# A change to a kernel

A Trainium2 kernel in raw Bass. Each change is traced through the code before it is run; then its result is given, and at the end why.

## The inputs

From the reference program:

~~~python
D_MODEL = 1024
BATCH = 1
SEQ = 512
DEPTH = 1
HEAD_DIM = 64
N_HEADS_A = 8
N_HEADS_B = 8
N_HEADS = N_HEADS_A + N_HEADS_B
D_A = N_HEADS_A * HEAD_DIM
D_B = N_HEADS_B * HEAD_DIM
D_MIX = D_A + D_B
N_IDX_HEADS = 4
IDX_DIM = 64
TOPK_MAX = 256
DIL_PATTERNS = ((128, 1), (512, 4), (2048, 16))
BLOCK = 128
N_BUCKETS = 32
MAX_DISTANCE = 128
EPS = 1e-6
SPLITS = (D_A, D_A, D_A, D_A, N_IDX_HEADS * IDX_DIM, IDX_DIM, N_IDX_HEADS, D_B, D_B, D_B, D_B)
D_IN = sum(SPLITS)
N_HEADS_2 = 8
N_KV = 2
GROUP = N_HEADS_2 // N_KV
ROT_DIM = HEAD_DIM // 4
ROPE_THETA = 500000.0
CMP_BLOCK = 32
CMP_STRIDE = 16
CMP_HIDDEN = 4 * HEAD_DIM
SEL_BLOCK = 64
SEL_TOPK = 16
WINDOW = 512
Q_BLOCK = 128
N_NSA_BRANCHES = 3
ATTN_WIDTH = N_HEADS_2 * HEAD_DIM
KV_WIDTH = N_KV * HEAD_DIM
POOL_WIDTH = 512
POOL_WINDOWS = (2, 4, 8, 16)
POOL_GROUP = POOL_WIDTH // len(POOL_WINDOWS)
D_FF = 4 * D_MODEL
IN_WIDTH = sum(IN_SIZES)
NEG_INF = -1e30
FORCE_SCORE = 1e4
_drawn_inputs = setup_inputs
def setup_inputs(seed=0):
    out = dict(first_inputs(seed))
    for name, value in second_inputs(seed + 1).items():
        if name != "x":
            out[name + "_2"] = value
    return out
def setup_inputs(seed=0):
    import zlib
    import numpy as np
    out = dict(_drawn_inputs(seed))
    spreads = {}
    factors = {'norm_gain': 5.57,
     'rel_bias': 6.114,
     'q_norm_a': 8.0,
     'k_norm_a': 8.0,
     'q_norm_b': 8.0,
     'k_norm_b': 8.0,
     'cmp_pe_k_2': 64.0,
     'cmp_pe_v_2': 64.0,
     'norm_mix_2': 8.0,
     'cmp_k_w1_2': 8.0,
     'cmp_k_w2_2': 8.0,
     'cmp_v_w1_2': 8.0,
     'cmp_v_w2_2': 8.0,
     'w_branch_attn_2': 8.0,
     'pool_scale_2': 25.301,
     'norm_mlp_2': 37.083}
    for name, (base, spread) in spreads.items():
        noise = np.random.default_rng([zlib.crc32(name.encode()), seed]).standard_normal(out[name].shape)
        drawn = base * np.exp(spread * noise) if base else spread * noise
        out[name] = __import__('jax').numpy.asarray(drawn.astype(out[name].dtype))
    for name, factor in factors.items():
        out[name] = (out[name] * factor).astype(out[name].dtype)
    return out
~~~

## The kernel

This version passes the check below. Parts that the changes do not touch are left out, as marked.

~~~python
from contextlib import ExitStack
import numpy as np
import concourse.bass as bass
from concourse import mybir
F32 = mybir.dt.float32
F32R = mybir.dt.float32r
ALU = mybir.AluOpType
ACT = mybir.ActivationFunctionType
AX = mybir.AxisListType
P = 128
S = 512
D = 1024
NT = S // P
KC = D // P
HD = 64
NH = 8
# ... lines 17 to 46 left out
UNIT = 1024
FIRST = IDX_HEADS * HD + HD + IDX_HEADS
RAW_UNITS, HI_UNITS = 5, 4
# ... lines 50 to 87 left out
def weight_groups(w):
    def cols(a, c, n, at=0, width=512):
        return (at, n, width, a[:, c:c + n].rearrange("(k p) n -> p k n", p=P))
# ... lines 91 to 94 left out
HEADED = ("kb", "qb", "vb", "ka", "qa", "va")
# ... lines 96 to 113 left out
    branch = [[(4 * P * n, 4 * P, P, w[a][:, P * e:P * (e + 1)].rearrange("(k p) n -> p k n", p=P))
               for n, a in enumerate(("w_branch_attn_2", "w_branch_pool_2"))] for e in range(KC)]
    return units, branch
def build(nc, w, out):
    groups = weight_groups(w)
    number = {name: n for n, (name, _) in enumerate(groups)}
    units, branch = weight_units(w)
    unit_of = {(name, k): u for u, (name, k, _, _) in enumerate(units)}
    U2 = unit_of[("kv2", 0)]
    sums_kept = nc.dram_tensor("sums_kept", (NP, P, PAIR), F32).ap()
    x_kept = nc.dram_tensor("x_kept", (NT, P, D), F32).ap()
    copies = nc.dram_tensor("bias_copies", (COPIES, 2 * NH, VEC), F32).ap()
    steps1 = [(i, br, 2 * c + r) for br in ("b", "a") for c in range(4) for i in range(NT) for r in range(2)]
    steps2 = [(i, br, 2 * m + r) for i in range(NT) for m in range(NH // 2) for br in ("s", "w") for r in range(2)]
    combos = [t for t, (i, br, h) in enumerate(steps1) if br == "a" and i > 0]
    NS = len(steps1)
# ... lines 130 to 136 stand in the diff
    filled = {tile: t for t, tile, k in fill1 if k == KC - 1}
    LOW1 = {1: unit_of[("zb", 3)], **{filled[tile] + 2: unit_of[tile] + HI_UNITS for tile in FILL1 if unit_of[tile] + HI_UNITS < U2}}
    SILU_STEP = [filled[FILL1[2 * n + 1]] for n in range(4)]
    WO = [(0, 0, 2), (0, 2, 2), (0, 4, 1), (0, 5, 1), (0, 6, 1), (0, 7, 1)] + [(1, k, 1) for k in (4, 5, 6, 7, 0, 1, 2, 3)]
    WO_HIGH = {46: 0, 48: 1, 50: 2, 53: 3, 55: 4, 59: 5, 61: 6, 63: 7}
    MIXED = [4, 5, 6, 7, 0, 1, 2, 3]
    ROW_AT = {58: ((0, 0),), 60: ((0, 1),), 62: ((0, 2),), 64: ((0, 4), (0, 5)), 66: ((0, 3), (1, 0))}
    ROUNDS = TOPK // 8 * (NT - 1)
    GB_HIGH = {9 * n + 7: unit_of[("gb", 6 + n)] for n in range(2)}
    BRANCH_HIGH = {59: 0, 62: 1}
    A1 = [("qi", 0), ("qi", 1), ("ki", 0)]
    LAST_ORDER = {g: (2, 3, 1, 0) if g == "va" else range(NT) for g in HEADED}
    A1 += [(g, i) for g in HEADED for i in LAST_ORDER[g]]
    A1_DENSE = len(A1)
    A1 += FILL1
    A2 = [(g, i) for g in ("kv2", "kwvg", "q2") for i in range(NT)]
# ... lines 153 to 161 left out
    AT = {tile: n for n, tile in enumerate(A1 + A2 + A3)}
# ... lines 163 to 178 left out
    with ExitStack() as ctx:
# ... lines 180 to 183 left out
        bank = [ctx.enter_context(nc.psum_tensor(f"bank{b}", [P, 512], F32)) for b in range(8)]
# ... lines 185 to 199 left out
        def region(n, at=None):
# ... lines 201 to 204 left out
        qk1 = region(2 * 4 * 4 * S).rearrange("p (b c m s) -> p b c m s", b=2, c=4, m=4)
        v1_at = used[0]
        v1 = {g: region(NT * 512).rearrange("p (i n) -> p i n", i=NT) for g in ("vb", "va")}
# ... lines 208 to 212 left out
        spans = {1: slice(0, 256), 2: slice(256, 640), 3: slice(640, 1152)}
# ... lines 214 to 228 left out
        probsT1 = [xflat[:, at0 + 2048:at0 + 2560], consts[:, C_STRIP:C_STRIP + S]]
        raws = logits1
        squared = [probsT1[0], junk[:, 0:512]]
# ... lines 232 to 279 left out
        h_tmp = {"h2": [qk1[:, 1, 3, m, :] for m in (0, 3)], "h3": ptmp}
        h_hi = half("h_hi", KC * S, ("hT", 0))
        h_lo = half("h_lo", KC * S, ("wring", (RAW_UNITS + HI_UNITS) * UNIT))
# ... lines 283 to 321 left out
        Q_HI, Q_LO, K_HI, K_LO = range(4)
        OUTS, MIX_HI, MIX_LO = Q_HI, Q_LO, K_HI
        mix_place = lambda k: (0, k - 4) if k >= 4 else (1, k)
        def wo_raw(n, k, count=1):
            if n == 0:
                return v1["vb"][:, k:k + count, :] if k < 4 else qk1[:, 0, k - 4:k - 4 + count, K_LO, :]
            return strips[:, k:k + count, :] if k < 4 else qk1[:, 0, k - 4:k - 4 + count, OUTS, :]
        def wo_low_of(n, k, count=1):
            if n == 0:
                return vb_half[:, k:k + count, :] if k < 4 else qk1_half[:, 0, k - 4:k - 4 + count, K_LO, :]
            return st_half[:, k:k + count, :] if k < 4 else qk1_half[:, 0, k - 4:k - 4 + count, OUTS, :]
        def wo_high_of(n, k, count=1):
            if n == 1 and k < 4:
                return sp_half[:, k:k + count, :]
            if n == 1:
                return za_half[:, k - 4:k - 3, :] if k < 6 else qk1_half[:, 1, 2:3, (K_LO, OUTS)[k % 2], :]
            return zb_half[:, k:k + count, :] if k < 4 else qk1_half[:, 1, (k - 4) // 2:(k - 4) // 2 + 1, (K_LO, OUTS)[k % 2], :]
# ... lines 339 to 349 left out
        f_at = (("arena", 26720), ("hT", 0), ("hT", 2 * D), ("arena", 24672), ("arena", 27744))
        f_low_at = (("wring", 12288), ("hT", D), ("hT", 3 * D), ("arena", 24672 + D), ("junk", 0))
        f_hi = [half(f"f_hi{n}", D, at) for n, at in enumerate(f_at)]
        f_lo = [half(f"f_lo{n}", D, at) for n, at in enumerate(f_low_at)]
        f_sum = [wring[:, 12288:12288 + D], hT[:, D:2 * D], hT[:, 3 * D:4 * D], arena[:, 24672 + D:24672 + 2 * D], junk[:, 0:D]]
        f_place = lambda m: 4 if m == 1 else m % 4
        pair_place = lambda m: (m + 2) % PAIR_PLACES
        pair_raw = lambda m: wring[:, PAIR * pair_place(m):PAIR * (pair_place(m) + 1)]
        sum_raw = [(wring[:, SLOT + PAIR * n:SLOT + PAIR * n + D], wring[:, SLOT + PAIR * n + D:SLOT + PAIR * (n + 1)]) for n in range(2)]
        sum_raw += [(junk[:, 0:D], arena[:, 27744:27744 + D])]
        f1_at = (2 * SLOT, 2 * SLOT + PAIR, 0, PAIR)
        def f1_half(h):
            return wring[:, f1_at[h % 4]:f1_at[h % 4] + PAIR].rearrange("p (k n) -> p k n", k=KC)
        def f1_cols(h):
            return w["w_ff1_2"][:, 2 * P * h:2 * P * (h + 1)].rearrange("(k p) n -> p k n", p=P)
        sum_out = [wring[:, 12288:12288 + D], arena[:, 26720:26720 + D]]
# ... lines 366 to 373 stand in the diff
            return bank[2 + u % 2][:, at:at + (i + 1) * P]
        ident = consts[:, C_ID:C_ID + P]
        strip0 = consts[:, C_STRIP:C_STRIP + S]
        ss = stats[:, 0:12]
        rs = stats[:, 12:24]
        wi = stats[:, 88:104].rearrange("p (i h) -> p i h", i=NT)
        wiT = region(S, zT_at + 4 * S)[HD:HD + IDX_HEADS, :]
        diag = [region(P, zT_at + P * i) for i in range(NT)]
        ones = region(P, zT_at + P * NT)
        rs_row = [xflat[:, at0 + 2560:at0 + 2944], stats[:, 284:412]]
        assert at0 + 2944 == NT * D
        top8 = stats[:, 104:112]
        squares_sum = stats[:, 24:56]
        head_norm = stats[:, 56:88]
        den = stats[:, 112:112 + NS]
        negm = stats[:, 176:176 + NS]
# ... lines 390 to 429 left out
        a_full = sem("a_full")
        a_free = sem("a_free")
# ... lines 432 to 447 left out
        s_full = sem("s_full")
        l_done = sem("l_done")
        e_done = sem("e_done")
        pv_done = sem("pv_done")
        o_free = sem("o_free")
# ... lines 453 to 524 left out
        def slot(name, width=512):
            s = number[name] % RING
            return wring[:, s * SLOT:(s + 1) * SLOT].rearrange("p (k n) -> p k n", n=width)
# ... lines 528 to 535 left out
        def unit_free(u):
# ... lines 537 to 539 left out
            return a_full, AT[(name, LAST_ORDER[name][3] if name in HEADED else k)] + 1
        def raw_unit(u):
            return wring[:, UNIT * (u % RAW_UNITS):UNIT * (u % RAW_UNITS) + unit_cols(u)]
        def unit_cols(u):
            width = units[u][2]
            return 2 * width if units[u][0] in NATS else KC * width
        block = ctx.enter_context(nc.Block())
        @block.sync
        def _(sp):
            def load_unit(u):
                if u >= RAW_UNITS:
                    sp.wait_ge(*unit_free(u - RAW_UNITS))
                _, _, width, parts = units[u]
                for at, cols, view in parts:
                    sp.dma_start(raw_unit(u).rearrange("p (k n) -> p k n", n=width)[:, :, at:at + cols], view)\
                        .then_inc(unit_in[u % RAW_UNITS], 16)
            def load_branch(e):
# ... lines 557 to 559 left out
                for at, cols, width, view in branch[e]:
                    dst = wring[:, branch_at[e % 3] + at:branch_at[e % 3] + at + cols]
                    sp.dma_start(dst.rearrange("p (k n) -> p k n", n=width), view).then_inc(branch_in[e % 3], 16)
# ... lines 563 to 579 left out
            for u in range(RAW_UNITS, U2):
                load_unit(u)
                c = u - unit_of[("za", 0)]
                if c >= 0:
                    sp.wait_ge(l_done, NH * (c + 1))
# ... lines 585 to 593 left out
            sp.wait_ge(l_done, HALF + 2 * NH)
            sp.wait_ge(combo_done, combos.index(HALF + 2 * NH + 2))
            sp.dma_start(wo_raw(1, 0, 4), wo[:, 0:4, 512:D]).then_inc(wo_in[2], 16)
            for n, (name, parts) in enumerate(groups):
# ... lines 598 to 602 left out
                for at, cols, width, view in parts:
                    sp.dma_start(slot(name, width)[:, :, at:at + cols], view).then_inc(w_in[n % RING], 16)
# ... lines 605 to 641 left out
            def load_pair(j):
                if j < 2:
                    sp.wait_ge(*last_use("w2o1"))
                elif j == 2:
# ... lines 646 to 684 left out
                        continue
                    sp.wait_ge((y_done, y_scaled)[n], order + 1)
                    sp.dma_start(out[0, i * P:(i + 1) * P, 512 * n:512 * (n + 1)], x[:, i, 512 * n:512 * (n + 1)]).then_inc(out_done, 16)
            sp.wait_ge(out_done, 32 * NT)
        def unit_arrived(eng, u):
            eng.wait_ge(unit_in[u % RAW_UNITS], 16 * sum(len(units[m][3]) for m in range(u % RAW_UNITS, u + 1, RAW_UNITS)))
        def pair_arrived(eng, m):
            eng.wait_ge(piece_in[pair_place(m)], 16 + sum(48 if n < NP else 16 for n in range(m % PAIR_PLACES, m + 1, PAIR_PLACES)))
        def arrived(eng, name):
            n = number[name]
            total = sum(len(g[1]) for g in groups[n % RING:n + 1:RING])
            eng.wait_ge(w_in[n % RING], 16 * total)
        @block.tensor
        def _(pe):
            mm = nc.tensor.matmul
# ... lines 700 to 707 stand in the diff
                    pe.wait_ge(t_free, n - 1)
                return bank[4 + n % 2]
            def three(b, weights, cols, act, rows, weights_first, start, stop):
                (w_high, w_low), (a_high, a_low) = weights, act
                for n, (wt, a) in enumerate(((w_high, a_high), (w_high, a_low), (w_low, a_high))):
                    lhs, rhs = wt[:, cols], a[:, rows]
                    if not weights_first:
                        lhs, rhs = rhs, lhs
                    last = mm(b, lhs, rhs, start=(start and n == 0), stop=(stop and n == 2))
                return last
            def unit(u):
                return u_hi[u % HI_UNITS], u_lo[u % RAW_UNITS]
            def nat_unit(name, k, width=512, tiles=range(NT), behind=None):
                u = unit_of[(name, k)]
                pe.wait_ge(u_lo_done, u + 1)
                for i in tiles:
                    if k == 0:
                        if name == "kb":
                            if i < 3:
                                pe.wait_ge(a_free, i + 1)
                        elif name == "kv2":
                            pe.wait_ge(h_lo_done, halves("h2", i, 1) + 1)
                            pe.wait_ge(r_free, R_BRANCH - NT + i + 1)
                        else:
                            pe.wait_ge(a_free, AT[(NATS[NATS.index(name) - 1], i)] + 1)
                    for c in range(2):
                        last = three(bank[i][:, 0:width], unit(u), slice(c * width, (c + 1) * width), (h_hi, h_lo),
                                     slice((2 * k + c) * S + i * P, (2 * k + c) * S + (i + 1) * P), False,
                                     2 * k + c == 0, 2 * k + c == KC - 1)
                    if k == 3:
                        last.then_inc(a_full, 1)
                    elif i == tiles[-1] and NT - 1 in tiles:
                        last.then_inc(nat_used, 1)
                    if behind is not None:
                        behind(k, i)
            def t_unit(name, e, chunks=range(KC), width=P):
                u = unit_of[(name, e)]
# ... lines 745 to 752 stand in the diff
            def h_transposes(name, xn, base, tiles=range(NT)):
                for i in tiles:
                    pe.wait_ge(xn_done, base - NT + i + 1)
                    for c in range(2):
                        b = t_bank((name, i, c))
                        for k in range(4):
                            last = nc.tensor.transpose(b[:, k * P:(k + 1) * P],
                                                       xn[:, i % 2, (4 * c + k) * P:(4 * c + k + 1) * P], ident)
                        last.then_inc(t_full, 1)
            def turn_heads(g, i):
                pe.wait_ge(headed_done, NT * ("kb", "qb", "ka", "qa").index(g) + i + 1)
                b = t_bank(("qk", g, i))
                for c in range(4):
                    last = nc.tensor.transpose(b[:, c * P:(c + 1) * P], raws[i][:, c * P:(c + 1) * P], ident)
                last.then_inc(t_full, 1)
# ... lines 768 to 771 left out
            for _ in range(12):
                mm(bank[3][:, 0:P], ones, ones, start=True, stop=True)
            for k in range(KC):
                if k == 0:
                    pe.wait_ge(first_hi_done, 1)
                    pe.wait_ge(h_hi_done, 1)
                    for m, width in enumerate((P, P, HD + IDX_HEADS)):
                        mm(bank[m][0:width, :], first_hi[:, 0, m * P:m * P + width], h_hi[:, 0:S], start=True, stop=False)
                    pe.wait_ge(first_lo_done, 1)
                    for m, width in enumerate((P, P, HD + IDX_HEADS)):
                        mm(bank[m][0:width, :], first_lo[:, 0, m * P:m * P + width], h_hi[:, 0:S], start=False, stop=False)
                    pe.wait_ge(h_lo_done, 1)
                    for m, width in enumerate((P, P, HD + IDX_HEADS)):
                        mm(bank[m][0:width, :], first_hi[:, 0, m * P:m * P + width], h_lo[:, 0:S], start=False, stop=False)
# ... lines 786 to 788 left out
                for m, width in enumerate((P, P, HD + IDX_HEADS)):
                    cols = slice(m * P, m * P + width)
                    last = three(bank[m][0:width, :], (first_hi[:, k, :], first_lo[:, k, :]), cols, (h_hi, h_lo),
                                 slice(k * S, (k + 1) * S), True, False, k == KC - 1)
# ... lines 793 to 795 left out
            mm(bank[6][0:2 * NH, 0:512], table_sb, bucket_sb[:, 0:512], start=True, stop=True)
            mm(bank[7][0:2 * NH, 0:P], table_sb, bucket_sb[:, 512:VEC], start=True, stop=True).then_inc(vec_full, 1)
# ... lines 798 to 800 left out
            for i in range(NT):
                last = mm(b[:, i * P:(i + 1) * P], ones, diag[i], start=True, stop=True)
            last.then_inc(t_full, 1)
            rows = lambda h: slice((h % 2) * HD, (h % 2) * HD + HD)
            def index_products(i, c):
# ... lines 806 to 812 left out
                for n, (q, k) in enumerate(((qi_hi, ki_hi), (qi_hi, ki_lo), (qi_lo, ki_hi))):
                    for h in range(2):
                        last = mm(bank[6 + h][:, 0:(i + 1) * P], q[rows(h), c, i * P:(i + 1) * P],
# ... lines 816 to 818 left out
            def index_weights():
                pe.wait_ge(a_free, AT[("ki", 0)] + 1)
# ... lines 821 to 839 left out
            pe.wait_ge(a_free, AT[("va", 3)] + 1)
            def pair1(t, done):
                for n, (q, k) in enumerate(((Q_HI, K_HI), (Q_HI, K_LO), (Q_LO, K_HI))):
                    for u in (t, t + 1):
                        i, br, h = steps1[u]
                        m = "ba".index(br)
                        last = mm(score_of1(u), qk1_half[rows(h), m, h // 2, q, i * P:(i + 1) * P],
                                  qk1_half[rows(h), m, h // 2, k, 0:(i + 1) * P], start=(n == 0), stop=(n == 2))
                if done:
                    last.then_inc(s_full, done)
            def turn1(u):
                pe.wait_ge(e_done, u + 1)
                b = t_bank(("pt", u))
                for j in range(steps1[u][0] + 1):
                    last = nc.tensor.transpose(b[:, j * P:(j + 1) * P], logits1[u % 4][:, j * P:(j + 1) * P], ident)
                last.then_inc(t_full, 1)
            def value1(u):
# ... lines 857 to 866 stand in the diff
                pe.wait_ge(o_free, o + 1)
                b = t_bank(("mx", o))
                for i in range(NT):
                    last = nc.tensor.transpose(b[:, i * P:(i + 1) * P], qk1[:, o // 4, o % 4, OUTS, i * P:(i + 1) * P], ident)
                last.then_inc(t_full, 1)
            def product1(b, i, n, j):
                k = MIXED[j]
                at, c = mix_place(k)
                return three(b, (wo_high_of(n, k)[:, 0, :], wo_low_of(n, k)[:, 0, :]), slice(0, 512),
                             (qk1_half[:, at, c, MIX_HI, :], qk1_half[:, at, c, MIX_LO, :]), slice(i * P, (i + 1) * P),
                             False, j == 0, j == KC - 1)
            def row1(n, j):
                k = MIXED[j]
                if j == 0:
                    pe.wait_ge(a_free, A1_END)
                pe.wait_ge(mixed_lo_done, j + 1)
                pe.wait_ge(wo_lo_done, [m for m, (half, c, count) in enumerate(WO) if half == n and c <= k < c + count][0] + 1)
                return product1(bank[n][:, :], 0, n, j)
            def first_row():
                row1(1, 1)
                mixed_transposes(NS // NH - 1)
                row1(0, 6)
                row1(1, 2)
                row1(0, 7).then_inc(r_full, 1)
                for j in range(3, KC):
                    last = row1(1, j)
                last.then_inc(r_full, 1)
            pe.wait_ge(t_free, TT[("qk", "qb", 3)] + 1)
            pe.wait_ge(rel_free, IDX_HEADS * (NT - 1))
            for t in range(0, NS + 4, 2):
# ... lines 897 to 908 stand in the diff
                for n, j in ROW_AT.get(t, ()):
                    row1(n, j)
                if t % NH == 2 and t >= 18:
                    mixed_transposes((t - 18) // NH)
                for n in range(2):
                    if 2 <= t < NS + 2:
                        turn1(t - 2 + n)
                    if 4 <= t:
                        value1(t - 4 + n)
            def residual(r0, ready, product, then, first_row=None):
                for i in range(NT):
                    if i == 0 and first_row is not None:
                        first_row()
                        continue
                    for n in range(2):
                        middle = n == 1 and i == 1 and first_row is not None
# ... lines 925 to 948 left out
            pe.wait_ge(a_free, AT[("kwvg", NT - 1)] + 1)
# ... lines 950 to 960 left out
            for m, name in enumerate(("ck", "cv")):
                pe.wait_ge(ckv_in[m], 16 * 8)
                b = a_bank((("hidk", "hidv")[m], 0))
                for c in range(2):
                    for j in range(16):
                        last = mm(b[:, 64 * c:64 * c + G2 * NC], ckv[name][:, j, c * P:(c + 1) * P],
# ... lines 967 to 979 left out
            pe.wait_ge(a_free, AT[("hidv", 0)] + 1)
            b = a_bank(("kcmp", 0))
            for g in range(G2):
                for m in range(2):
                    last = mm(b[0:NC, g * HD:(g + 1) * HD], hidk[:, m, g, 0:NC], ccw[:, 0, m, :], start=(m == 0), stop=(m == 1))
            last.then_inc(a_full, 1)
            b = a_bank(("vcmp", 0))
            for g in range(G2):
                for m in range(2):
                    last = mm(b[:, g * HD:(g + 1) * HD], hidv[:, m, g, :, :].rearrange("p r c -> p (r c)"), ccw[:, 1, m, :],
                              start=(m == 0), stop=(m == 1))
            last.then_inc(a_full, 1)
            for e in range(4, 8):
# ... lines 993 to 1001 left out
                three(a_bank(("pm", e - 4))[:, :], (poolw_hi, poolw_lo), slice((e - 4) * P, (e - 3) * P), (uT_hi, uT_lo),
                      slice((e - 4) * S, (e - 3) * S), True, True, True).then_inc(a_full, 1)
# ... lines 1004 to 1006 left out
            for i in range(NT):
                for m in range(NH // 2):
                    at = (i % 2 * NH + 2 * m) * NCP
                    k = slice(m // 2 * 2 * NCP, (m // 2 + 1) * 2 * NCP)
                    for s, (q, kc) in enumerate(((q2T_hi, kcT_hi), (q2T_hi, kcT_lo), (q2T_lo, kcT_hi))):
                        last = mm(bank[6 + i // 2][:, at:at + 2 * NCP], q[:, m, i * P:(i + 1) * P], kc[:, k], start=(s == 0), stop=(s == 2))
# ... lines 1013 to 1024 left out
            pe.wait_ge(a_free, AT[("vcmp", 0)] + 1)
            pe.wait_ge(t_free, TT[("ec", 1)] + 1)
            ec_by_group = ecT.rearrange("p (i g s) -> p i g s", i=NT, g=G2)
            for c in range(4):
                if c >= 2:
                    pe.wait_ge(co_free, c - 1)
                mm(bank[6 + c % 2][:, :], vdiag[:, c // 2, c % 2 * P:(c % 2 + 1) * P], ec_by_group[:, :, c // 2, :],
                   start=True, stop=True).then_inc(co_full, 1)
            def pair2(t, done):
                for n, (q, k) in enumerate(((q2T_hi, kT2_hi), (q2T_hi, kT2_lo), (q2T_lo, kT2_hi))):
                    for u in (t, t + 1):
                        i, br, h = steps2[u]
                        m = G2 * "sw".index(br) + h // GROUP
                        last = mm(score_of2(u), q[rows(h), h // 2, i * P:(i + 1) * P],
# ... lines 1039 to 1047 left out
            def value2(t):
# ... lines 1049 to 1054 left out
                if t % NH == 0:
                    pe.wait_ge(o_free, NS // NH + o - 1)
                for j in range(i + 1):
                    for part in (pt_hi, pt_lo):
                        last = mm(bank[6 + o % 2][:, at:at + 256], v2_both[:, "sw".index(br), j, h // GROUP, :, :].rearrange("p m d -> p (m d)"),
# ... lines 1060 to 1063 left out
            def branch_product(at, chunks=range(4)):
# ... lines 1065 to 1069 left out
                for k in chunks:
                    last = three(bank[(2 * NT + at) % 4][:, :], (br_hi[e % 3], br_lo[e % 3]), slice((4 * n + k) * P, (4 * n + k + 1) * P),
                                 act, slice(k * S, (k + 1) * S), True, k == 0, k == 3)
                if chunks[-1] == 3:
                    last.then_inc(r_full, 1)
            for t in range(0, NS + 6, 2):
                if t < NS:
                    grouped = steps2[t][0] <= 1
                    if not grouped or t % 4 == 0:
                        pe.wait_ge(l_done, NS + t)
                    if not grouped:
                        pair2(t, 2)
                    elif t % 4 == 0:
# ... lines 1083 to 1091 left out
                if t == NS:
                    pe.wait_ge(a_free, A2_END)
# ... lines 1094 to 1110 left out
            def product2(b, i, n, k):
                if i == 0 and n == 0:
                    pe.wait_ge(m_lo_done, k + 1)
                return three(b, (w2o_hi[n], w2o_lo[n]), slice(k * 512, (k + 1) * 512), (m_hi[k], m_lo[k]),
                             slice(i * P, (i + 1) * P), False, k == 0, k == KC - 1)
# ... lines 1116 to 1118 left out
            def ff_tile(c, first, end):
                for k in range(KC):
                    last = three(bank[AT[("ff", c)] % 2][:, first:end], (w_hi[ring3(c)], w_lo[ring3(c)]), slice(k * P, (k + 1) * P),
                                 (h_hi, h3_lo), slice(k * S + first, k * S + end), True, k == 0, k == KC - 1)
# ... lines 1123 to 1139 left out
            pe.wait_ge(a_free, A2_END + NF - 2)
            def product(m, t, b, tokens, cols, start, stop, low=0):
                w = (s_hi[m % 4], s_lo[pair_place(m)])
                f = (f_hi[f_place(m)], f_lo[f_place(m)])
                token = slice(tokens + t * P, tokens + (t + 1) * P)
                high, lows = slice(cols, cols + S), slice(low + cols, low + cols + S)
                mm(b, f[0][:, token], w[0][:, high], start=start, stop=False)
                mm(b, f[1][:, token], w[0][:, high], start=False, stop=False)
                return mm(b, f[0][:, token], w[1][:, lows], start=False, stop=stop)
# ... lines 1149 to 1154 left out
            for m in range(NP - 2):
                pe.wait_ge(f_lo_done, m + 1)
                for q in range(4):
                    if m == 0 and q == 3:
                        pe.wait_ge(a_free, A2_END + NF)
# ... lines 1160 to 1194 left out
        def _(act):
# ... lines 1196 to 1200 left out
            def take(tile):
                n = AT[tile]
# ... lines 1203 to 1208 left out
                elif kind == "ki":
# ... lines 1210 to 1212 left out
                elif kind in ("va", "vb"):
                    last = run(v1[kind][:, i, :], b[:, :], ACT.Copy, scale=rs[:, i:i + 1])
                elif kind in ("kb", "qb", "ka", "qa"):
# ... lines 1216 to 1222 left out
                elif kind == "kv2":
# ... lines 1224 to 1227 left out
                elif kind == "kwvg":
# ... lines 1229 to 1231 left out
                elif kind == "q2":
                    last = run(q2[:, i * 512:(i + 1) * 512], b[:, :], ACT.Copy)
                elif kind == "pool":
                    last = run(uT[:, i, :], b[:, :], ACT.Copy)
                elif kind == "hidk":
                    for c in range(2):
                        last = run(hidk[:, c, :, 0:NC], b[:, 64 * c:64 * c + G2 * NC].rearrange("p (g c) -> p g c", g=G2), ACT.Gelu_apprx_tanh)
                elif kind == "hidv":
# ... lines 1240 to 1243 left out
                elif kind == "kcmp":
                    src = b[0:NC, 0:G2 * HD].rearrange("p (g d) -> p g d", g=G2).unsqueeze(2).to_broadcast([NC, G2, 2, HD])
                    last = run(kcn[0:NC, :, :, :], src, ACT.Copy)
                elif kind == "vcmp":
                    for r in range(4):
                        rows = slice(NCP * r, NCP * r + NCP)
                        last = run(vdiag[rows, :, r * HD:(r + 1) * HD], b[rows, 0:G2 * HD].rearrange("p (g d) -> p g d", g=G2), ACT.Copy)
                elif kind == "gb" and i >= 2:
                    last = run(gbT[:, i, :], b[:, :], ACT.Copy)
                elif kind in ("ga", "gb"):
                    last = run((gaT if kind == "ga" else gbT)[:, i, :], b[:, :], ACT.Sigmoid)
                elif kind == "pm":
# ... lines 1256 to 1258 left out
                elif kind == "ff":
# ... lines 1260 to 1262 left out
                last.then_inc(a_free, 1)
            def exps(t, steps, base, dens, logits):
                act.wait_ge(l_done, base + t + 1)
# ... lines 1266 to 1302 left out
            def input_high(name, i):
                for c in range(2):
                    act.wait_ge(t_free, TT[(name, i, c)] + 1)
                    run(h_hi[:, :].rearrange("p (k s) -> p k s", k=KC)[:, 4 * c:4 * c + 4, i * P:(i + 1) * P],
# ... lines 1307 to 1314 left out
            for k in range(KC):
# ... lines 1316 to 1319 left out
                run(h_hi[:, k * S:(k + 1) * S], first[:, k, 0:S], ACT.Copy, scale=small[:, V_G1 + k:V_G1 + k + 1]).then_inc(h_hi_done, 1)
# ... lines 1321 to 1374 left out
            def wo_high(m):
# ... lines 1376 to 1387 left out
                if n == 1 and k < 4:
                    act.wait_ge(l_done, HALF + NH * (3 if k < 2 else 4))
                run(wo_high_of(n, k, count), wo_raw(n, k, count), ACT.Copy).then_inc(wo_hi_done, 1)
            def silu(tile):
                act.wait_ge(a_free, AT[tile] + 1)
                z = zT[:, (0 if tile[0] == "za" else 4) + tile[1], :]
                run(z, z, ACT.Silu).then_inc(z_done, 1)
            def take_turned(u):
# ... lines 1396 to 1400 left out
                run(probsT1[u % 2][:, 0:n], bank[4 + k % 2][:, 0:n], ACT.Copy).then_inc(t_free, 1)
            for t in range(NS):
# ... lines 1403 to 1405 left out
                if t - 2 in SILU_STEP:
                    for n in range(2):
                        silu(FILL1[2 * SILU_STEP.index(t - 2) + n])
# ... lines 1409 to 1439 left out
            for tile in A2[:A2_DENSE]:
# ... lines 1441 to 1444 left out
                if tile == ("ga", 0):
# ... lines 1446 to 1448 left out
                    for n, br in enumerate("sw"):
                        act.wait_ge(a_free, AT[("kv2" if br == "s" else "kwvg", NT - 1)] + 1)
# ... lines 1451 to 1489 left out
            def low_rows(o):
                act.wait_ge(pv_done, NS + NH * (o + 1))
                if o >= 1:
                    act.wait_ge(o_free, NS // NH + o)
# ... lines 1494 to 1525 left out
            for e in range(KC):
                n, c = e // 4, slice(UNIT * (e % 4), UNIT * (e % 4 + 1))
# ... lines 1528 to 1536 left out
            def unit_hi(m):
# ... lines 1538 to 1541 left out
                if m >= 3:
                    act.wait_ge(a_full, AT[("ff", m - 3)] + 1)
# ... lines 1544 to 1556 left out
            def place_free(m, side):
                if m >= 4:
                    act.wait_ge(pair_used, m - 3)
                elif side == "w":
                    act.wait_ge(a_full, AT[("ff", min(NF - 3 + m, NF - 1))] + 1)
                elif m > 0:
# ... lines 1563 to 1632 left out
        def _(dve):
# ... lines 1634 to 1639 left out
            def norm(base, i, xn):
# ... lines 1641 to 1644 left out
                v.tensor_scalar(xn[:, i % 2, :], x[:, i, :], rs[:, base + i:base + i + 1], None, ALU.mult).then_inc(xn_done, 1)
            def head_sum(g, i):
                m = NT * ("kb", "qb", "ka", "qa").index(g) + i
                dve.wait_ge(a_free, AT[(g, i)] + 1)
# ... lines 1649 to 1656 left out
            def head_low(g, i):
# ... lines 1658 to 1662 left out
                v.scalar_tensor_tensor(place[:, :, lo, :], bank[4 + n % 2][:, :].rearrange("p (c s) -> p c s", c=4),
                                       small[:, gain:gain + 1], place[:, :, hi, :].bitcast(F32), ALU.mult, ALU.subtract).then_inc(t_free, 1)
# ... lines 1665 to 1673 left out
            def take_halves(name, i, factor, lo):
                tmps = [h_tmp[name][c].rearrange("p (k s) -> p k s", k=4) for c in range(2)]
                for c in range(2):
# ... lines 1677 to 1682 left out
                    v.tensor_tensor(tmps[c], bank[4 + n % 2][:, :].rearrange("p (k s) -> p k s", k=4), by, ALU.mult).then_inc(t_free, 1)
                for c in range(2):
# ... lines 1685 to 1687 left out
                    v.tensor_tensor(part(lo), tmps[c], part(h_hi).bitcast(F32), ALU.subtract).then_inc(h_lo_done, 1)
# ... lines 1689 to 1694 left out
            def qi_low(c):
                dve.wait_ge(qi_hi_done, c + 1)
                dve.wait_ge(a_free, AT[("qi", c)] + 1)
                v.tensor_tensor(qi_lo[:, c, :], qiT[:, c, :], qi_hi[:, c, :].bitcast(F32), ALU.subtract).then_inc(qi_lo_done, 1)
            dve.wait_ge(small_in, 16)
            for k in range(KC):
# ... lines 1701 to 1703 left out
                v.scalar_tensor_tensor(h_lo[:, k * S:(k + 1) * S], first[:, k, 0:S], small[:, V_G1 + k:V_G1 + k + 1],
                                       h_hi[:, k * S:(k + 1) * S].bitcast(F32), ALU.mult, ALU.subtract).then_inc(h_lo_done, 1)
# ... lines 1706 to 1711 left out
            for i in range(NT):
                v.tensor_scalar(diag[i], ident, rs[:, i:i + 1], None, ALU.mult).then_inc(diag_done, 1)
# ... lines 1714 to 1720 left out
            dve.wait_ge(a_free, AT[("ki", 0)] + 1)
            dve.wait_ge(t_full, TT[("rsb", 0)] + 1)
            v.tensor_tensor(kiT, kiT, row_bank[:, :], ALU.mult).then_inc(ki_scaled, 1)
            v.tensor_copy(rs_row[0], row_bank[:, 0:3 * P])
            v.tensor_copy(rs_row[1], row_bank[:, 3 * P:S]).then_inc(t_free, 1)
# ... lines 1726 to 1730 left out
            v.tensor_tensor(wi, bank[4 + TT[("wi", 0)] % 2][:, 0:NT * IDX_HEADS].rearrange("p (i h) -> p i h", i=NT), by_tile, ALU.mult)\
                .then_inc(t_free, 1)
            dve.wait_ge(t_free, TT[("wi", 0)] + 1)
            step(v.tensor_tensor(wi, wi, by_tile, ALU.mult))
            low(3)
            for i in range(1, NT):
# ... lines 1737 to 1739 left out
                for h in range(IDX_HEADS):
                    r = 4 * (i - 1) + h
                    dve.wait_ge(rel_taken, r + 1)
                    if h == 0:
                        ins = v.tensor_scalar(s, rels[r % 2][:, 0:n], wi[:, i, 0:1], None, ALU.mult)
                    else:
                        ins = v.scalar_tensor_tensor(s, rels[r % 2][:, 0:n], wi[:, i, h:h + 1], s, ALU.mult, ALU.add)
# ... lines 1747 to 1755 left out
            per_slot = {"qb": (1, 2, 2, 2), "vb": (3, 3, 3, 3), "ka": (3, 4, 3, 2), "qa": (3, 3, 2, 1), "va": (2, 2, 2, 2)}
# ... lines 1757 to 1769 left out
                        head_low(done, 2 * k - 2)
                        head_low(done, 2 * k - 1)
                    search(counts[k + 1])
            def bias1(t):
                i, br, h = steps1[t]
                if br == "a":
                    if i == 0 and h % 2 == 0:
                        dve.wait_ge(strips_a_in[h // 2], 16 * P // COPIES)
                    if i > 0:
                        c = combos.index(t)
                        dve.wait_ge(combo_done, c + 1)
                        return combo[c % 2][:, 0:(i + 1) * P]
                return strips[:, h, (NT - 1 - i) * P:S]
            def finish1(o):
                dve.wait_ge(e_done, NH * (o + 1))
# ... lines 1785 to 1791 stand in the diff
                k = MIXED[o]
                dve.wait_ge(t_full, n + 1)
                dve.wait_ge(t_free, n)
                dve.wait_ge(z_done, FILL1.index(("zb" if k >= 4 else "za", k % 4)) + 1)
                v.tensor_tensor(zT[:, k, :], zT[:, k, :], bank[4 + n % 2][:, :], ALU.mult).then_inc(t_free, 1)
            def gate_rows(tile):
# ... lines 1798 to 1805 stand in the diff
                dve.wait_ge(mixed_hi_done, o + 1)
                v.tensor_tensor(qk1_half[:, at, c, MIX_LO, :], zT[:, k, :], qk1_half[:, at, c, MIX_HI, :].bitcast(F32), ALU.subtract)\
                    .then_inc(mixed_lo_done, 1)
            def wo_low(m):
                n, k, count = WO[m]
                dve.wait_ge(wo_hi_done, m + 1)
                v.tensor_tensor(wo_low_of(n, k, count), wo_raw(n, k, count), wo_high_of(n, k, count).bitcast(F32), ALU.subtract)\
                    .then_inc(wo_lo_done, 1)
            dve.wait_ge(strips_b_in, 16 * P // COPIES)
            for t in range(0, NS + 4, 2):
                for u in (t, t + 1):
                    if u < NS:
                        n = (steps1[u][0] + 1) * P
                        b = bias1(u)
                        dve.wait_ge(s_full, u + 1)
                        if u >= 4:
                            dve.wait_ge(t_full, TT[("pt", u - 4)] + 1)
                        v.tensor_tensor_reduce(logits1[u % 4][:, 0:n], score_of1(u), b, -1.0, BIG, ALU.add, ALU.min,
# ... lines 1824 to 1829 stand in the diff
                        n = (steps1[u][0] + 1) * P
                        dve.wait_ge(t_full, k + 1)
                        if u > HALF:
                            dve.wait_ge(t_free, k)
# ... lines 1834 to 1842 stand in the diff
                if t >= 10 and t % NH == 2:
                    finish1((t - 10) // NH)
                if t >= 20 and t % NH == 4:
                    mixed_low((t - 20) // NH)
                for u in (t, t + 1):
                    if u in LOW1:
                        low(LOW1[u])
                    if WO_HIGH.get(u - 2, 5) < 5:
                        wo_low(WO_HIGH[u - 2])
            mixed_low(6)
            mix(7)
            dve.wait_ge(wo_lo_done, 9)
            wo_low(9)
            mixed_low(7)
            for m in range(10, 14):
                wo_low(m)
# ... lines 1859 to 1861 left out
            for i in range(NT):
                add_x(0, i, [0])
                if i >= 1:
                    take_halves("h2", i - 1, V_G2, h_lo)
# ... lines 1866 to 1869 left out
            take_halves("h2", NT - 1, V_G2, h_lo)
            for u in range(4, 11):
                low(U2 + u)
            def rope(view, heads, cos, sin, n=P, tiles=NT):
# ... lines 1874 to 1876 left out
                v.tensor_tensor(tmp[0], x1, cos, ALU.mult)
                v.tensor_tensor(tmp[1], x2, sin, ALU.mult)
                v.tensor_tensor(tmp[2], x2, cos, ALU.mult)
                step(v.tensor_tensor(tmp[3], x1, sin, ALU.mult))
# ... lines 1881 to 1884 left out
            dve.wait_ge(a_free, AT[("kwvg", NT - 1)] + 1)
# ... lines 1886 to 1894 left out
            for m in range(2):
                pe_at = (V_PEK, V_PEV)[m]
                for g in range(G2):
                    n = TT[("kv", m, g)]
                    dve.wait_ge(t_full, n + 1)
                    for half in range(2):
                        rows = slice(half * HD, (half + 1) * HD)
# ... lines 1902 to 1915 left out
            dve.wait_ge(a_free, AT[("q2", NT - 1)] + 1)
# ... lines 1917 to 1921 left out
            for c in range(4):
                dve.wait_ge(qk2_hi_done, 4 + c + 1)
                src = bank[4 + TT[("q2", c)] % 2] if c < 2 else bank[4 + c]
                v.scalar_tensor_tensor(q2T_lo[:, c, :], src[:, :], SCALE, q2T_hi[:, c, :].bitcast(F32), ALU.mult, ALU.subtract)\
# ... lines 1926 to 1935 left out
            dve.wait_ge(a_free, AT[("kcmp", 0)] + 1)
# ... lines 1937 to 1949 left out
            for r in range(2):
                rows = slice(r * HD, (r + 1) * HD)
# ... lines 1952 to 1956 left out
            by_head = lambda a: a.rearrange("p (i h c) -> p i h c", i=2, h=NH)
            for n in range(2):
# ... lines 1959 to 1963 left out
                step(v.tensor_tensor(by_head(e), by_head(bank[6 + n][:, :]), seen, ALU.add))
# ... lines 1965 to 1971 left out
            step(v.tensor_tensor(cdh, cdh, sees, ALU.mult))
            step(v.tensor_tensor(cdh, cdh, gates[:, :, 0:NH], ALU.mult))
            for n in range(2):
                part = ec[:, 512 * n:512 * (n + 1)].rearrange("p (m c) -> p m c", c=NCP)
                v.tensor_tensor(part, part, cden[:, 16 * n:16 * (n + 1)].unsqueeze(2).to_broadcast([P, 16, NCP]), ALU.mult).then_inc(cp_done, 1)
# ... lines 1977 to 1990 left out
            def collect2(o):
# ... lines 1992 to 1996 left out
                for r in range(2):
                    v.tensor_tensor(turned[r * HD:(r + 1) * HD, :].rearrange("p (m s) -> p m s", m=2), cut(bank[6 + o % 2][0:HD, :], r),
                                    cut(lo_rows, r), ALU.add).then_inc((turned_done, o_free)[r], 1)
# ... lines 2000 to 2002 left out
                dve.wait_ge(o_free, NS // NH + o + 1)
# ... lines 2004 to 2014 left out
            def score2(u):
# ... lines 2016 to 2021 left out
                v.tensor_tensor_reduce(logits2[u % 6][:, 0:n], score_of2(u), bias2(u), -1.0, BIG, ALU.add, ALU.min,
                                       negm[:, u:u + 1]).then_inc(l_done, 1)
            R = 2 * NT
            def gate(at):
# ... lines 2026 to 2030 left out
                v.tensor_tensor(g[:, e, :], g[:, e, :], bank[(R + at) % 4][:, :], ALU.mult).then_inc(r_free, 1)
# ... lines 2032 to 2061 left out
            for e in range(KC):
# ... lines 2063 to 2069 left out
                n, c = e // 4, slice(UNIT * (e % 4), UNIT * (e % 4 + 1))
# ... lines 2071 to 2115 left out
            def half_of(i, n, at):
                dve.wait_ge(ss_done, 3 * NT + at)
                v.tensor_scalar(first_half[:, i:i + 1], ssf[:, 2 * i + n:2 * i + n + 1], 1.0 / D, EPS, ALU.mult, ALU.add).then_inc(half_done, 1)
# ... lines 2119 to 2121 left out
            def finish(n, i):
                dve.wait_ge(inverse_done, n + 1)
                v.scalar_tensor_tensor(x[:, i, 0:512], x[:, i, 0:512], rsf[:, i:i + 1], gfin[:, 0:512], ALU.mult, ALU.mult).then_inc(y_done, 1)
# ... lines 2125 to 2176 left out
        def _(pool):
# ... lines 2178 to 2189 left out
            def scale_heads(g):
                by_head = lambda a: a.rearrange("p (h d) -> p h d", h=NH)
                pool.wait_ge(head_inv_done, ("kb", "qb", "ka", "qa").index(g) + 1)
                for i in range(NT):
                    by = head_norm[:, NH * i:NH * i + NH].unsqueeze(2).to_broadcast([P, NH, HD])
                    nc.gpsimd.tensor_tensor(by_head(raws[i]), by_head(raws[i]), by, ALU.mult).then_inc(headed_done, 1)
# ... lines 2196 to 2207 left out
            for c, t in enumerate(combos):
# ... lines 2209 to 2211 left out
                if c >= 2:
                    pool.wait_ge(l_done, combos[c - 2] + 1)
# ... lines 2214 to 2232 left out
            for n, width in enumerate(POOL_WINDOWS):
                pool.wait_ge(a_free, AT[("pool", n)] + 1)
                src, shift, k = uT[:, n, :], 1, 0
                while shift < width:
# ... lines 2237 to 2242 left out
                g.tensor_tensor(src[:, 0:16], src[:, 0:16], consts[:, C_INV + 16 * n:C_INV + 16 * n + 16], ALU.mult)
                link(g.tensor_scalar(src[:, 16:S], src[:, 16:S], 1.0 / width, None, ALU.mult))
                g.tensor_tensor(uT[:, n, :], src, uT[:, n, :], ALU.subtract).then_inc(pooled, 1)
                pool.wait_ge(pooled, n + 1)
            def add_turned(o):
                pool.wait_ge(turned_done, o + 1)
                pool.wait_ge(o_free, NS // NH + o + 1)
# ... lines 2250 to 2253 left out
            for u, (i, br, h) in enumerate(steps2):
# ... lines 2255 to 2258 left out
                g.tensor_scalar(place, place, den2[:, u:u + 1], gates[:, i, at:at + 1], ALU.mult, ALU.mult).then_inc(scaled, 1)
                if u in (3, 5, 7, 9):
                    n = (u - 3) // 2
                    pool.wait_ge(a_free, AT[("pm", n)] + 1)
# ... lines 2263 to 2266 left out
                if u in (59, 61):
                    pool.wait_ge(br_hi_done, 1)
                    part = slice((u - 59) * 256, (u - 59) * 256 + 512)
                    g.tensor_tensor(br_lo[0][:, part], wring[:, branch_at[0]:branch_at[0] + UNIT][:, part], br_hi[0][:, part].bitcast(F32),
                                    ALU.subtract).then_inc(br_lo_done, 1)
            def side_totals(j):
                pool.wait_ge(a_free, AT[("ff", 2 * j + 1)] + 1)
# ... lines 2274 to 2291 left out
            def side_sum(m):
                if m >= 4:
                    pool.wait_ge(pair_used, m - 3)
                elif m > 1:
# ... lines 2296 to 2325 left out
            for n, i in enumerate((2, 0, 3, 1)):
                pool.wait_ge(ss_done, 3 * NT + n + 1)
                g.tensor_tensor(x[:, i, 512:D], x[:, i, 512:D], gfin[:, 512:D], ALU.mult).then_inc(y_gained, 1)
# ... lines 2329 to 2358 left out
~~~

## The check

Each version is built for the chip and then run in the instruction-level simulator with its race detector on. The run must end, and the outputs must be finite and agree with the reference within bounds. A version can fail by a data race, a semaphore race, a deadlock, NaN or inf, wrong values, a read of memory that it has not written, or a refusal by the build. The simulator fills memory that was never written with NaN and refuses most reads of bytes that still belong to an earlier tile. The race detector takes semaphore waits and drains, with what follows from them, as order. Queue order serves between TensorE's matmuls and transposes, except in the row-tile case below; on another engine it does not order a compute instruction's write after an earlier compute instruction's read, whatever the distance. It also counts as data races, when nothing orders them, two engines on one PSUM bank and 32-partition quadrant, reads included; two matmuls from different row tiles of one tiling mode into one bank and quadrant; and two Pool instructions in which different Q7 cores both read or both write the same 16 partitions, the cores being counted from each operand's start partition. A wait on an engine's compute instruction covers its earlier compute instructions. Most reads of SBUF or PSUM bytes last written under another tensor's name are refused, padding included.

## Change 1, to the kernel above

~~~diff
--- before.py
+++ after.py
@@ -130,7 +130,7 @@
     HALF = NS // 2
     FILL1 = [(g, c) for g in ("zb", "za") for c in range(4)]
     FILL2 = [("gb", e) for e in range(2, 8)]
-    fill1 = [(m * 7 // 8, FILL1[m // KC], m % KC) for m in range(KC * len(FILL1))]
+    fill1 = [(m // 8 * 7 + (0, 0, 1, 2, 3, 3, 4, 5)[m % 8], FILL1[m // KC], m % KC) for m in range(KC * len(FILL1))]
     GB2_FRONT = 3
     fill2 = [(m - GB2_FRONT if m < 32 else 32 + (m - 32) * 4 // 3 if m < 44 else 2 * m - 40, FILL2[m // KC], m % KC)
              for m in range(GB2_FRONT, KC * len(FILL2))]
@@ -366,8 +366,7 @@
         ff_pair = lambda j: ffT[:, 2 * j:2 * j + 2, :].rearrange("p c s -> p (c s)")
         def score_of1(u):
             i = steps1[u][0]
-            at = 256 if i == 1 else 0
-            return bank[2 + u % 2][:, at:at + (i + 1) * P]
+            return bank[(2 + u % 2, 7 - 6 * (u % 2))[i % 2]][:, 0:(i + 1) * P]
         def score_of2(u):
             i = steps2[u][0]
             at = 256 if i <= 1 and u % 4 >= 2 else 0
@@ -700,8 +699,8 @@
             def a_bank(tile):
                 n = AT[tile]
                 if n >= 2:
-                    pe.wait_ge(a_free, n - 1)
-                return bank[n % 2]
+                    pe.wait_ge(a_free, n if tile in FILL1 else n - 1)
+                return bank[0 if tile in FILL1 else n % 2]
             def t_bank(tile):
                 n = TT[tile]
                 if n >= 2:
@@ -745,8 +744,9 @@
                 if chunks[0] == 0:
                     pe.wait_ge(u_lo_done, u + 1)
                     a_bank((name, e))
+                b = bank[0 if (name, e) in FILL1 else AT[(name, e)] % 2]
                 for k in chunks:
-                    last = three(bank[AT[(name, e)] % 2][0:width, :], unit(u), slice(k * width, (k + 1) * width), (h_hi, h_lo),
+                    last = three(b[0:width, :], unit(u), slice(k * width, (k + 1) * width), (h_hi, h_lo),
                                  slice(k * S, (k + 1) * S), True, k == 0, k == KC - 1)
                 if chunks[-1] == KC - 1:
                     last.then_inc(a_full, 1)
@@ -857,10 +857,10 @@
                 i, br, h = steps1[u]
                 o, at = u // NH, u % NH * HD
                 pe.wait_ge(t_free, TT[("pt", u)] + 1)
-                if u % NH == 0 and o >= 2:
-                    pe.wait_ge(o_free, o - 1)
+                if u % NH == 0 and o >= 1:
+                    pe.wait_ge(o_free, o)
                 for j in range(i + 1):
-                    last = mm(bank[6 + o % 2][:, at:at + HD], probsT1[u % 2][:, j * P:(j + 1) * P],
+                    last = mm(bank[6][:, at:at + HD], probsT1[u % 2][:, j * P:(j + 1) * P],
                               v1["v" + br][:, j, h * HD:(h + 1) * HD], start=(j == 0), stop=(j == i))
                 last.then_inc(pv_done, 1)
             def mixed_transposes(o):
@@ -897,12 +897,14 @@
                 if t == HALF:
                     pe.wait_ge(t_free, TT[("qk", "qa", 3)] + 1)
                 if t < NS:
-                    if t >= 2 and t % NH != 2:
-                        pe.wait_ge(l_done, t)
-                    if t % NH == 0:
-                        pair1(t, 0)
-                        pair1(t + 2, 4)
-                    elif t % NH != 2:
+                    if t % 4 == 0:
+                        if t > 0:
+                            pe.wait_ge(l_done, t)
+                        pair1(t, 2)
+                        if t > 0:
+                            pair1(t + 2, 2)
+                    elif t == 2:
+                        pe.wait_ge(a_free, AT[("va", 1)] + 1)
                         pair1(t, 2)
                     fill(fill1, t)
                     fill(fill1, t + 1)
@@ -1785,7 +1787,7 @@
                 step(v.reciprocal(gr, den[:, NH * o:NH * (o + 1)]))
                 dve.wait_ge(pv_done, NH * (o + 1))
                 by_head = lambda a: a.rearrange("p (h d) -> p h d", h=NH)
-                v.tensor_tensor(by_head(qk1[:, o // 4, o % 4, OUTS, :]), by_head(bank[6 + o % 2][:, :]),
+                v.tensor_tensor(by_head(qk1[:, o // 4, o % 4, OUTS, :]), by_head(bank[6][:, :]),
                                 gr.unsqueeze(2).to_broadcast([P, NH, HD]), ALU.mult).then_inc(o_free, 1)
             def mix(o):
                 n = TT[("mx", o)]
@@ -1798,8 +1800,8 @@
                 n = AT[tile]
                 z = zT[:, (0 if tile[0] == "za" else 4) + tile[1], :]
                 dve.wait_ge(a_full, n + 1)
-                v.tensor_tensor(z[:, 0:3 * P], bank[n % 2][:, 0:3 * P], rs_row[0], ALU.mult)
-                v.tensor_tensor(z[:, 3 * P:S], bank[n % 2][:, 3 * P:S], rs_row[1], ALU.mult).then_inc(a_free, 1)
+                v.tensor_tensor(z[:, 0:3 * P], bank[0][:, 0:3 * P], rs_row[0], ALU.mult)
+                v.tensor_tensor(z[:, 3 * P:S], bank[0][:, 3 * P:S], rs_row[1], ALU.mult).then_inc(a_free, 1)
             def mixed_low(o):
                 k = MIXED[o]
                 at, c = mix_place(k)
@@ -1824,6 +1826,9 @@
                                                negm[:, u:u + 1]).then_inc(l_done, 1)
                 if t >= 18 and t % NH == 2:
                     mix((t - 18) // NH)
+                for f, tile, k in fill1:
+                    if f in (t, t + 1) and k == KC - 1:
+                        gate_rows(tile)
                 for u in (t - 2, t - 1):
                     if 0 <= u < NS and not (u % 2 == 1 and u >= HALF):
                         k = TT[("pt", u)]
@@ -1834,9 +1839,6 @@
                         if u >= 2:
                             dve.wait_ge(pv_done, u - 1)
                         v.tensor_copy(probsT1[u % 2][:, 0:n], bank[4 + k % 2][:, 0:n]).then_inc(t_free, 1)
-                for f, tile, k in fill1:
-                    if f in (t, t + 1) and k == KC - 1:
-                        gate_rows(tile)
                 if t == 0:
                     for i in range(1, NT):
                         v.tensor_scalar(mask_of[i], score_of[i], TAKEN, NEG, ALU.not_equal, ALU.mult).then_inc(masks_done, 1)
~~~

### Trace

1. The diff, hunk by hunk.
   - `fill1`: step numbers become 7n + (0,0,1,2,3,3,4,5). `filled`, `LOW1` and `SILU_STEP` derive from it.
   - `score_of1`: even i uses banks 2/3, odd i uses banks 7/1, always from column 0.
   - `a_bank`: FILL1 tiles wait `a_free` ≥ n and take bank 0.
   - `t_unit`: the same bank choice.
   - `value1`: always bank 6; waits `o_free` ≥ o for o ≥ 1.
   - Score loop: pairs issue at t = 0, t = 2, then two pairs at every t%4 == 0; `s_full` rises by 2 per pair; new wait on `("va", 1)`.
   - `finish1` reads bank 6; `gate_rows` reads bank 0.
   - The VectorE loop runs `gate_rows` before the probs copies.

2. Score order. steps1 has i = (t%8)//2, NS = 64, HALF = 32. The old schedule issued two pairs at t%8 == 0 and one each at 4 and 6.
   - New, t=0: pair 0 (i=0, banks 2,3). t=2: pair 2 (i=1, banks 7,1).
   - t=4: waits `l_done` ≥ 4; pair 4 (i=2, banks 2,3) follows reads of u=0,1; pair 6 (i=3, banks 7,1) follows reads of u=2,3.
   - t=8: waits 8; pair 8 reuses 2,3 after u=4,5, and pair 10 reuses 7,1 after u=6,7.
   - t=60: waits 60; pairs 60 and 62.
   - Each pair is issued exactly once. `s_full` ends at 64, and after pair t it is t+2, which meets `dve.wait_ge(s_full, u + 1)` for both. At t=32 the qa wait still stands before pairs 32 and 34. The score banks are ordered by `l_done`.

3. First use of banks 7 and 1. Bank 7 last held index products; `pe.wait_ge(rel_free, IDX_HEADS * (NT - 1))`, a count of 12, stands before the loop. Bank 1 held va tile 1. `LAST_ORDER["va"]` is (2,3,1,0), so the wait on `("va", 3)` frees banks 2 and 3 only; the new `pe.wait_ge(a_free, AT[("va", 1)] + 1)` covers bank 1. Closed by that line.

4. Row tiles. Do two row tiles meet in one bank? `rows(h)` gives u even partitions 0–63 and u odd 64–127. Even u writes banks 2 and 7, odd u writes 3 and 1, so the two halves never share a bank. `index_products` wrote bank 7 from the other half (h=1), but its data was consumed before `rel_free` reached 12. The PSUM page of the Trainium skill reports collisions of row tiles running together; a semaphore stands between here.

5. Bank 0 for the fills. A1_DENSE is 3 + 24 = 27, so zb0 has n=27 and waits 27: every dense tile taken, va 0 in bank 0 included. zb1 waits 28, after `gate_rows(zb0)` has raised `a_free`. PE chunks of tile n lie at 7n..7n+5; gates fall at f = 5,12,19,26,33,40,47,54, in VectorE trips 4,12,18,26,32,40,46,54. The next tiles start at 7,14,21,28,35,42,49, in PE trips 6,14,20,28,34,42,48. Every gate trip precedes the next start. Two chunks on one step already occurred in the old list, at m=0,1.

6. Does moving `gate_rows` ahead of the copies form a cycle? In VectorE trip 4 the gate waits for zb0's `a_full`, from PE `fill(5)` in trip 4. In PE trip t the fill comes before `turn1(t-2)`. It needs only earlier trips: `turn1(t-4)`, whose t_bank wait reaches back to copies from VectorE trip t-4, and `value1(t-6)`, whose probs were copied in trip t-4. `mix` precedes the gate and needs `mixed_transposes` of PE trip t, which itself follows the fill. The copies of trip t are needed by nothing before the fill of trip t, so no cycle arises.

7. PE trip 0 now waits for va 0 at `fill(0)`, and pair 2 follows it. Could ScalarE take va 0 only after `exps(2)`, which needs `s_full` 3? The va 0 `take` has no printed dependence on the loop, but its place in the ScalarE queue is in left-out lines. No printed line shows a cycle.

8. Bank 6 single-buffered. `value1(8)`, PE trip 12, waits `o_free` 1. `finish1(0)` runs in VectorE trip 10 after `pv_done` 8, which `value1(7)` gives in PE trip 10. In trip 10 the copies of u=8,9 need `turn1(8)`, `value1(6)`, `turn1(9)`, `value1(7)`, all in PE trip 10. Middle: u=40, PE trip 44, needs `finish1(4)`, trip 42. Last: u=56, PE trip 60, needs `finish1(6)`, trip 58; `finish1(7)` is trip 66, within range(0, 68, 2). Writes and reads of bank 6 alternate under `o_free` and `pv_done`. Per-head `start` clears bits of the bank, not data, and each head's j group finishes before the next, so sums stand.

9. Derived steps. `SILU_STEP` is 12,26,40,54, so silu runs at ScalarE t=14,28,42,56, after gate trips 12,26,40,54. `mix(0)` at t=18 wants zb0 (silu at 14), `mix(4)` at 50 wants za0 (42), `mix(6)` at 66 wants za2 (56). `LOW1` keys become 1,7,14,21,28. `low` for za0 in trip 6 needs zb0 consumed (`a_full`, PE trip 4) and za0 loaded; the load precedes `sp.wait_ge(l_done, NH * (c + 1))`. za2's low in trip 20 needs `l_done` 16 from that wait. The ScalarE high halves are in left-out lines, keyed unseen; a shift by one step leaves the margin in place wherever they follow `filled` or `LOW1`.

10. Does bank 1 clash with `row1` at the tail? `ROW_AT` places row1(1,0) at t=66. Bank 1 was last read as score u=63. At t=64 PE runs `turn1(63)`, waiting `e_done` 64; `exps` waits `l_done` for that step, so the read is ordered. row1(0,0) at t=58 in bank 0 waits `a_free` ≥ A1_END, after gate trip 54.

11. Other readers. FILL1 results are read by `gate_rows` alone; `take` handles the remaining tiles, whose banks are unchanged. Bank 7's later users come after `mixed_transposes(7)`, which waits `o_free` 8, and after `e_done` 64. Both gate halves read the same bank 0, and the increment sits on the second, which covers the first.

12. `a_free` is raised by ScalarE for dense tiles and by VectorE for fills. The first VectorE increment follows zb0's `a_full`, which follows `a_free` ≥ 27, so no wait at 26 or 27 can be met by a fill's increment.

13. Weighing: the riskiest new accesses are pair 2 into bank 1 and row1(1,0) over u=63's scores, closed by the `("va", 1)` wait and by `turn1`'s `e_done` wait. The left-out ScalarE order leaves a small hang risk. The forecast is a pass.

Verdict before the run: it passes the check (chance of passing: 84 in 100).

### Result

The version passed the check. It also gave the right result on a Trainium2 chip.

## Why change 1 passed

A near version failed with a data race:

~~~text
PsumBankConflict: PSUM bank conflict (core 0): Activation READ(bank1) and the earlier PE WRITE(bank1) both use PSUM bank 1, partitions 0-31, and nothing orders them: the earlier instruction is PE instruction #782 and engine Activation is only synchronized with PE instructions through #764.
Prior Instruction I-1536 :  PE Matmult out=[dt.float32@bank1_set:[[512, 128], [1, 256]]] in=[dt.float32r@qk1_half_92_set+1049600:[[16384, 64], [1, 256]], dt.float32r@qk1_half_92_set+1049216:[[16384, 64], [1, 128]]] start_tensor_calc=False stop_tensor_calc=True tile_size=(64, 128) tile_position=(64, 0)  update:S[s_full]+=2
[cut]
~~~

From that version to this one:

~~~diff
--- before.py
+++ after.py
@@ -902,5 +902,9 @@
                             pe.wait_ge(l_done, t)
                         pair1(t, 2)
-                        pair1(t + 2, 2)
+                        if t > 0:
+                            pair1(t + 2, 2)
+                    elif t == 2:
+                        pe.wait_ge(a_free, AT[("va", 1)] + 1)
+                        pair1(t, 2)
                     fill(fill1, t)
                     fill(fill1, t + 1)
~~~

The fragile place is the first use of bank 1 for scores. `score_of1` now sends odd u with odd i to bank 1, where the dense tile va 1 was accumulated and where ScalarE's `take` reads it. `LAST_ORDER` runs va as (2, 3, 1, 0), so the wait `pe.wait_ge(a_free, AT[("va", 3)] + 1)` before the loop covers tiles 2 and 3 only.

In the near version, `pair1(t + 2, 2)` ran unguarded at t = 0. Its matmul into `bank1`, 256 columns wide (i = 1) at `tile_position=(64, 0)` (odd head), with `update:S[s_full]+=2`, is u = 3 of pair 2. The message names ScalarE's read of bank 1 against that earlier write; the read is likely the `take` of va 1.

This version holds pair 2 back to t = 2 behind `pe.wait_ge(a_free, AT[("va", 1)] + 1)`. `take` ends in `last.then_inc(a_free, 1)`, so ScalarE's read has finished before the write. The deciding rule, two engines on one bank and quadrant with no order, is in the message, and the PSUM page of the Trainium skill reports it as a hardware error. Later reuse of bank 1 is ordered by `l_done`.

The trace in hindsight. The forecast was right. Step 3 decided it: it named bank 1, the va order and the new wait.

Step 3's "Bank 7 last held index products" and step 4's "`index_products` wrote bank 7 from the other half (h=1)" stand: the printed code shows no later writer of bank 7 before the score loop.

Step 12 is right that "no wait at 26 or 27 can be met by a fill's increment", since zb0 has n = 27 and its products wait for 27.

Step 7 rested on left-out ScalarE order, and step 9 on left-out high-half order; the pass settles both for the simulator, and the chip run gave the right result.

To carry over. When scores or other products move into a bank that an earlier phase used, find that bank's last reader in the order in which its tiles are really taken, and check that the wait before the first new write covers that very tile.
